# Scheduling blocks removed from the whole kernel, shallower weight prefetch, and a layer-1 query projection done in token halves

A Trainium2 kernel in Tile, reviewed for correctness before it was run.

## The reference

~~~python
import math
import jax, jax.numpy as jnp
from jax import lax
import numpy as np
D_MODEL = 1024
BATCH = 1
SEQ = 512
DEPTH = 2
CHUNK = 64
N_MIXERS = 2
MIX_WIDTH = D_MODEL // 2
SGU_CHUNK = 128
SGU_HEADS = 4
SGU_HEAD_DIM = MIX_WIDTH // SGU_HEADS
CONV_WIDTH = 3
N_MEM = 256
XA_HEADS = 4
XA_HEAD_DIM = MIX_WIDTH // XA_HEADS
N_EXPERTS = 16
N_GROUPS = 4
GROUP_SIZE = N_EXPERTS // N_GROUPS
TOP_K = 2
D_EXPERT = D_MODEL // 2
N_A = (DEPTH + 1) // 2
N_B = DEPTH // 2
ALPHA = (2 * DEPTH) ** 0.25
BETA = (8 * DEPTH) ** -0.25
LN_EPS = 1e-5
kernel_name = "hybrid_gmlp_shortconv_memxattn_grouped_moe"
def layer_norm(x, g, b):
    xf = x.astype(jnp.float32)
    mu = xf.mean(-1, keepdims=True)
    var = jnp.square(xf - mu).mean(-1, keepdims=True)
    y = (xf - mu) * lax.rsqrt(var + LN_EPS) * g.astype(jnp.float32) + b.astype(jnp.float32)
    return y.astype(x.dtype)
def spatial_gating(z, ln_g, ln_b, w_s, b_s):
    u, v = jnp.split(z, 2, axis=-1)
    v = layer_norm(v, ln_g, ln_b)
    bsz, seq, _ = v.shape
    v = v.reshape(bsz, seq // SGU_CHUNK, SGU_CHUNK, SGU_HEADS, SGU_HEAD_DIM)
    frame_chunk = jnp.arange(SGU_CHUNK) // CHUNK
    mask = frame_chunk[:, None] >= frame_chunk[None, :]
    w = jnp.where(mask[None], w_s, jnp.zeros_like(w_s))
    mixed = jnp.einsum('hij,bcjhd->bcihd', w, v) + b_s.T[None, None, :, :, None]
    return u * mixed.reshape(bsz, seq, MIX_WIDTH)
def short_conv_mixer(z, conv_w):
    bg, cg, xt = jnp.split(z, 3, axis=-1)
    h = cg * xt
    h = lax.conv_general_dilated(
        h, conv_w[:, None, :].astype(h.dtype), window_strides=(1,),
        padding=[(CONV_WIDTH - 1, 0)], dimension_numbers=('NWC', 'WIO', 'NWC'),
        feature_group_count=MIX_WIDTH)
    return bg * h
def memory_cross_attention(q, mem, w_kv):
    bsz, seq, _ = q.shape
    n_mem = mem.shape[1]
    k, v = jnp.split(mem @ w_kv, 2, axis=-1)
    q = q.reshape(bsz, seq, XA_HEADS, XA_HEAD_DIM)
    k = k.reshape(bsz, n_mem, XA_HEADS, XA_HEAD_DIM)
    v = v.reshape(bsz, n_mem, XA_HEADS, XA_HEAD_DIM)
    s = jnp.einsum('bshd,bmhd->bhsm', q, k).astype(jnp.float32) * (XA_HEAD_DIM ** -0.5)
    p = jax.nn.softmax(s, axis=-1).astype(v.dtype)
    o = jnp.einsum('bhsm,bmhd->bshd', p, v)
    return o.reshape(bsz, seq, MIX_WIDTH)
def grouped_moe(x, router_w, router_b, w_gate, w_up, w_down):
    bsz, seq, d = x.shape
    xt = x.reshape(-1, d)
    scores = jax.nn.sigmoid(jnp.dot(xt.astype(jnp.float32), router_w.astype(jnp.float32)))
    sel = scores + router_b.astype(jnp.float32)
    group_score = lax.top_k(sel.reshape(-1, N_GROUPS, GROUP_SIZE), TOP_K)[0].sum(-1)
    top_group = jnp.argmax(group_score, axis=-1)
    expert_group = jnp.arange(N_EXPERTS) // GROUP_SIZE
    in_group = expert_group[None, :] == top_group[:, None]
    _, idx = lax.top_k(jnp.where(in_group, sel, -jnp.inf), TOP_K)
    gate = jnp.take_along_axis(scores, idx, axis=-1)
    gate = gate / gate.sum(-1, keepdims=True)
    combine = jnp.einsum('tk,tke->te', gate,
                         jax.nn.one_hot(idx, N_EXPERTS, dtype=jnp.float32)).astype(x.dtype)
    out = jnp.zeros_like(xt)
    for e in range(N_EXPERTS):
        h = jax.nn.silu(xt @ w_gate[e]) * (xt @ w_up[e])
        out = out + combine[:, e:e + 1] * (h @ w_down[e])
    return out.reshape(bsz, seq, d)
def setup_inputs(seed: int = 0) -> dict:
    key = jax.random.key(seed)
    ks = jax.random.split(key, 20)
    d = D_MODEL
    def nrm(k, shape, scale):
        return jax.random.normal(k, shape, jnp.float32) * scale
    x = nrm(ks[0], (BATCH, SEQ, d), 1.0)
    mem = nrm(ks[1], (BATCH, N_MEM, d), 1.0)
    w_in_a = nrm(ks[2], (N_A, d, 3 * MIX_WIDTH), d ** -0.5)
    sgu_ln_g = 1.0 + nrm(ks[3], (N_A, MIX_WIDTH), 0.02)
    sgu_ln_b = nrm(ks[4], (N_A, MIX_WIDTH), 0.02)
    sgu_w = nrm(ks[5], (N_A, SGU_HEADS, SGU_CHUNK, SGU_CHUNK), SGU_CHUNK ** -0.5)
    sgu_b = 1.0 + nrm(ks[6], (N_A, SGU_HEADS, SGU_CHUNK), 0.02)
    w_in_b = nrm(ks[7], (N_B, d, 4 * MIX_WIDTH), d ** -0.5)
    conv_w = nrm(ks[8], (N_B, CONV_WIDTH, MIX_WIDTH), CONV_WIDTH ** -0.5)
    kv_scale = jnp.concatenate([jnp.ones((MIX_WIDTH,), jnp.float32),
                                jnp.full((MIX_WIDTH,), BETA, jnp.float32)]) * (d ** -0.5)
    w_kv = nrm(ks[9], (DEPTH, d, 2 * MIX_WIDTH), 1.0) * kv_scale
    w_out = nrm(ks[10], (DEPTH, 2 * MIX_WIDTH, d), BETA * (2 * MIX_WIDTH) ** -0.5)
    ln1_g = 1.0 + nrm(ks[11], (DEPTH, d), 0.02)
    ln1_b = nrm(ks[12], (DEPTH, d), 0.02)
    router_w = nrm(ks[13], (d, N_EXPERTS), d ** -0.5)
    router_b = nrm(ks[14], (N_EXPERTS,), 0.01)
    w_gate = nrm(ks[15], (DEPTH, N_EXPERTS, d, D_EXPERT), d ** -0.5)
    w_up = nrm(ks[16], (DEPTH, N_EXPERTS, d, D_EXPERT), d ** -0.5)
    w_down = nrm(ks[17], (DEPTH, N_EXPERTS, D_EXPERT, d), BETA * D_EXPERT ** -0.5)
    ln2_g = 1.0 + nrm(ks[18], (DEPTH, d), 0.02)
    ln2_b = nrm(ks[19], (DEPTH, d), 0.02)
    return {"x": x, "mem": mem, "w_in_a": w_in_a, "sgu_ln_g": sgu_ln_g, "sgu_ln_b": sgu_ln_b,
            "sgu_w": sgu_w, "sgu_b": sgu_b, "w_in_b": w_in_b, "conv_w": conv_w,
            "w_kv": w_kv, "w_out": w_out, "ln1_g": ln1_g, "ln1_b": ln1_b,
            "router_w": router_w, "router_b": router_b, "w_gate": w_gate, "w_up": w_up,
            "w_down": w_down, "ln2_g": ln2_g, "ln2_b": ln2_b}
def reference(x, mem, w_in_a, sgu_ln_g, sgu_ln_b, sgu_w, sgu_b, w_in_b, conv_w,
              w_kv, w_out, ln1_g, ln1_b, router_w, router_b, w_gate, w_up, w_down,
              ln2_g, ln2_b):
    for i in range(DEPTH):
        j = i // N_MIXERS
        if i % N_MIXERS == 0:
            z = x @ w_in_a[j]
            uv = jax.nn.gelu(z[..., :2 * MIX_WIDTH], approximate=False)
            tok = spatial_gating(uv, sgu_ln_g[j], sgu_ln_b[j], sgu_w[j], sgu_b[j])
            q = z[..., 2 * MIX_WIDTH:]
        else:
            z = x @ w_in_b[j]
            tok = short_conv_mixer(z[..., :3 * MIX_WIDTH], conv_w[j])
            q = z[..., 3 * MIX_WIDTH:]
        xa = memory_cross_attention(q, mem, w_kv[i])
        o = jnp.concatenate([tok, xa], axis=-1) @ w_out[i]
        x = layer_norm(ALPHA * x + o, ln1_g[i], ln1_b[i])
        f = grouped_moe(x, router_w, router_b, w_gate[i], w_up[i], w_down[i])
        x = layer_norm(ALPHA * x + f, ln2_g[i], ln2_b[i])
    return x
_drawn_inputs = setup_inputs
def setup_inputs(seed=0):
    import zlib
    import numpy as np
    out = dict(_drawn_inputs(seed))
    spreads = {}
    factors = {'sgu_ln_g': 6.394, 'sgu_ln_b': 3.727, 'sgu_b': 5.247}
    for name, (base, spread) in spreads.items():
        noise = np.random.default_rng([zlib.crc32(name.encode()), seed]).standard_normal(out[name].shape)
        drawn = base * np.exp(spread * noise) if base else spread * noise
        out[name] = __import__('jax').numpy.asarray(drawn.astype(out[name].dtype))
    for name, factor in factors.items():
        out[name] = (out[name] * factor).astype(out[name].dtype)
    return out
~~~

## The kernel before

This version deadlocked:

~~~text
DeadlockException: Deadlock detected!
Tile split_413_4940 (needed by I-4941, InstActivation from kernel.py::87) is waiting for a slot of tag 'pg2' of pool 'pages' (bufs=1); all of that tag's slots are held by split_392_4623.
Tile split_421_5157 (needed by I-5158, InstActivation from kernel.py::87) is waiting for a slot of tag 'pg15' of pool 'pages' (bufs=1); all of that tag's slots are held by kt_97_1672.
Tile split_422_5184 (needed by I-5185, InstActivation from kernel.py::87) is waiting for a slot of tag 'pg6' of pool 'pages' (bufs=1); all of that tag's slots are held by split_401_4666.
Tile split_424_5213 (needed by I-5214, InstActivation from kernel.py::87) is waiting for a slot of tag 'pg22' of pool 'pages' (bufs=1); all of that tag's slots are held by split_408_4855.
Tile split_425_5248 (needed by I-5249, InstActivation from kernel.py::87) is waiting for a slot of tag 'pg16' of pool 'pages' (bufs=1); all of that tag's slots are held by split_410_4884.
Tile split_427_5277 (needed by I-5278, InstActivation from kernel.py::87) is waiting for a slot of tag 'pg1' of pool 'pages' (bufs=1); all of that tag's slots are held by split_411_4911.
Tile split_432_5381 (needed by I-5382, InstActivation from kernel.py::87) is waiting for a slot of tag 'pg4' of pool 'pages' (bufs=1); all of that tag's slots are held by raw_407_4825.
[cut]
~~~

~~~python
import math
from contextlib import ExitStack
import concourse.bass as bass
import concourse.tile as tile
from concourse import mybir
from concourse._compat import with_exitstack
import concourse._compat as _compat
def _warn_once_fixed(msg, *args, **kwargs):
    pass
_compat.warn_once_per_call_stack = _warn_once_fixed
_compat.log.warn_once_per_call_stack = _warn_once_fixed
FT = mybir.dt.float32
FR = mybir.dt.float32r
BF = mybir.dt.bfloat16
I32 = mybir.dt.int32
AF = mybir.ActivationFunctionType
OP = mybir.AluOpType
AX = mybir.AxisListType
P = 128
D = 1024
KB = D // P
S = 512
NC = S // P
MW = 512
NMEM = 256
H = 4
E = 16
G = 4
FE = 512
ALPHA = 4.0 ** 0.25
EPS = 1e-5
SCALE = 128.0 ** -0.5
BIG = 3.0e38
N_PAGES = 24
SKIP = 1 << 20
@with_exitstack
def trunk(ctx, tc, x, mem, w_in_a, sgu_ln_g, sgu_ln_b, sgu_w, sgu_b, w_in_b, conv_w, w_kv, w_out,
          ln1_g, ln1_b, router_w, router_b, w_gate, w_up, w_down, ln2_g, ln2_b, out):
    nc = tc.nc
    vec, act, pool_e, pe, sp = nc.vector, nc.scalar, nc.gpsimd, nc.tensor, nc.sync
    consts = ctx.enter_context(tc.tile_pool(name="consts", bufs=1))
    small = ctx.enter_context(tc.tile_pool(name="small", bufs=2))
    pages = ctx.enter_context(tc.tile_pool(name="pages", bufs=1))
    psum = ctx.enter_context(tc.tile_pool(name="psum", bufs=1, space=bass.MemoryType.PSUM))
    dram = ctx.enter_context(tc.tile_pool(name="dram", bufs=1, space=bass.MemoryType.DRAM))
    free_pages = list(range(N_PAGES))
    held = {}
    uid = [0]
    def page(name, shape, dtype=FT):
        assert free_pages, f"no page for {name}; held: {sorted(v[1] for v in held.values())}"
        i = free_pages.pop(0)
        uid[0] += 1
        t = pages.tile(shape, dtype, name=f"{name}_{uid[0]}", tag=f"pg{i}", bufs=1)
        held[id(t)] = (i, name, t)
        return t
    def drop(*ts):
        for t in ts:
            free_pages.append(held.pop(id(t))[0])
    def acc(name="acc"):
        return psum.tile([P, 512], FT, name=name, tag="A", bufs=4)
    def bank(shape, name="bank"):
        return psum.tile(shape, FT, name=name, tag="B", bufs=3)
    def tiny(n, name):
        return psum.tile([P, n], FT, name=name, tag="R", bufs=1)
    class Stream:
        def __init__(self):
            self.todo, self.raw, self.ready = [], [], []
            self.keep, self.ahead, self.stop, self.sent = 0, 5, 0, 0
            self.hold, self.count, self.on_pool = False, 0, lambda n: False
            self.after = None
        def add(self, w, k0, n0):
            n = w.shape[1]
            self.todo.append(bass.AP(tensor=w.tensor, offset=w.offset + k0 * n + n0,
                                     ap=[[n, P], [P * n, 4], [1, 512]]))
        def fetch(self):
            self.sent += 1
            t = page("raw", [P, 4, 512])
            sp.dma_start(t, self.todo.pop(0))
            self.raw.append([t, 0])
        def split(self):
            r = self.raw[0]
            t, h = r
            g = page("split", [P, 2, 2, 512], FR)
            src = t[:, 2 * h:2 * h + 2]
            low = pool_e if self.on_pool(self.count) else vec
            with ExitStack() if self.after is None else tc.issue_after(self.after):
                act.activation(g[:, 0], src, AF.Copy)
            low.tensor_tensor(g[:, 1], src, g[:, 0], op=OP.subtract)
            self.count += 1
            self.ready.append(g)
            r[1] += 1
            if r[1] == 2:
                self.raw.pop(0)
                drop(t)
        def pump(self):
            while True:
                if not self.hold and len(self.ready) < self.ahead and self.raw and len(free_pages) > 0:
                    self.split()
                elif len(self.todo) > self.stop and len(free_pages) > self.keep + max(0, self.ahead - len(self.ready)):
                    self.fetch()
                else:
                    return
        def next(self):
            if not self.ready:
                self.pump()
            return self.ready.pop(0)
        def done(self, g):
            drop(g)
            self.pump()
    W = Stream()
    def mm3(o, a, b, start, stop):
        pe.matmul(o, a[0], b[0], start=start, stop=False)
        pe.matmul(o, a[0], b[1], start=False, stop=False)
        pe.matmul(o, a[1], b[0], start=False, stop=stop)
    def split_to(hi, lo, src):
        r = act.activation(hi, src, AF.Copy)
        vec.tensor_tensor(lo, src, hi, op=OP.subtract)
        return r
    block = ExitStack()
    block.enter_context(tc.block(schedule_with_timeline_sim=False))
    ident = consts.tile([P, P], FT, name="ident")
    onep = page("ones", [P, P])
    ones = onep[:, :]
    vec.memset(ones, 1.0)
    pool_e.affine_select(out=ident, in_=ones, pattern=[[-1, P]], base=0, channel_multiplier=1,
                         compare_op=OP.is_equal, fill=0.0)
    xs = [page("x", [P, 2, D]) for _ in range(2)]
    xrow = [xs[c // 2][:, c % 2, :] for c in range(NC)]
    memp = page("mem", [P, 2, D])
    def weights_kv(i):
        w = w_kv[i]
        for n in range(2):
            for k in range(2):
                W.add(w, k * 512, n * 512)
    def weights_cols(w, n):
        for k in range(2):
            W.add(w, k * 512, n * 512)
    def weights_out(i):
        w = w_out[i]
        for n in range(2):
            for k in (1, 0):
                W.add(w, k * 512, n * 512)
    weights_kv(0)
    sp.dma_start(memp, mem[0].rearrange("(m p) d -> p m d", p=P))
    W.fetch()
    W.fetch()
    for c in range(NC):
        xload = sp.dma_start(xrow[c], x[0, c * P:(c + 1) * P, :])
    W.fetch()
    tri = consts.tile([P, P], BF, name="tri")
    pool_e.affine_select(out=tri, in_=ones, pattern=[[1, P]], base=0, channel_multiplier=-1,
                         compare_op=OP.is_gt, fill=0.0)
    ones_b = consts.tile([P, P], BF, name="ones_b")
    vec.memset(ones_b, 1.0)
    slot1 = consts.tile([P, P], FT, name="slot1")
    pool_e.iota(slot1, pattern=[[1, P]], base=1, channel_multiplier=0, allow_small_or_imprecise_dtypes=True)
    before = consts.tile([P, 16], FT, name="before")
    pool_e.affine_select(out=before.rearrange("p (a b) -> p a b", a=4),
                         in_=ones[:, :16].rearrange("p (a b) -> p a b", a=4),
                         pattern=[[1, 4], [-1, 4]], base=0, channel_multiplier=0,
                         compare_op=OP.is_gt, fill=0.0)
    desc4 = consts.tile([P, G], FT, name="desc4")
    pool_e.iota(desc4, pattern=[[-1, G]], base=G, channel_multiplier=0, allow_small_or_imprecise_dtypes=True)
    drop(onep)
    row1 = small.tile([P, NC], FT, name="row1")
    pool_e.iota(row1, pattern=[[P, NC]], base=1, channel_multiplier=1, allow_small_or_imprecise_dtypes=True)
    tok = consts.tile([P, NC, E, 4], FR, name="tok")
    vec.tensor_copy(tok[:, :, :, 0:2], row1[:, :, None, None].to_broadcast([P, NC, E, 2]))
    thr = consts.tile([P, 3 * E], FT, name="thr")
    pool_e.iota(thr, pattern=[[0, E], [P, 3]], base=P, channel_multiplier=0, allow_small_or_imprecise_dtypes=True)
    eidx = consts.tile([1, 3 * E], I32, name="eidx")
    pool_e.iota(eidx, pattern=[[1, E], [0, 3]], base=0, channel_multiplier=0)
    def late_dma(dst, src):
        with tc.issue_after(xload.ins):
            sp.dma_start(dst, src)
    rw = consts.tile([P, KB, E], FT, name="rw")
    late_dma(rw, router_w.rearrange("(k p) e -> p k e", p=P))
    rb = consts.tile([P, E], FT, name="rb")
    late_dma(rb, bass.AP(tensor=router_b.tensor, offset=router_b.offset, ap=[[0, P], [1, E]]))
    cwr = consts.tile([12, P], FT, name="cwr")
    late_dma(cwr, conv_w.rearrange("o t (b p) -> (o t b) p", p=P))
    cw = consts.tile([P, 3, 4], FT, name="cw")
    sgu = page("sgu", [P, 3, H, P])
    sgw, sgb, sgt = sgu[:, 0], sgu[:, 1], sgu[:, 2]
    late_dma(sgw, bass.AP(tensor=sgu_w.tensor, offset=sgu_w.offset, ap=[[P, P], [P * P, H], [1, P]]))
    late_dma(sgb.rearrange("p h i -> p (h i)"),
                  bass.AP(tensor=sgu_b.tensor, offset=sgu_b.offset, ap=[[0, P], [1, H * P]]))
    x1d = [dram.tile([S, D], FT, name=f"x1d{i}") for i in range(2)]
    rd = [dram.tile([S, D], FT, name=f"rd{i}") for i in range(2)]
    def bcast_rows(dst, src):
        act.dma_start(dst, bass.AP(tensor=src.tensor, offset=src.offset, ap=[[0, P], [1, src.shape[-1]]]))
    def transposed(src, n, hi, lo, col):
        for q in range(n // 4):
            t = bank([P, 4, P], "tr")
            for k in range(4):
                pe.transpose(t[:, k, :], src[:, (4 * q + k) * P:(4 * q + k + 1) * P], ident)
            r = split_to(hi(q)[:, :, col:col + P], lo(q)[:, :, col:col + P], t)
        return r
    memh = page("memh", [P, KB, NMEM], FR)
    meml = page("meml", [P, KB, NMEM], FR)
    for m in range(2):
        last_mem = transposed(memp[:, m], KB, lambda q: memh[:, 4 * q:4 * q + 4], lambda q: meml[:, 4 * q:4 * q + 4], m * P)
    drop(memp)
    def keys_values():
        kt = page("kt", [P, 2, H, NMEM], FR)
        vt = page("vt", [P, 2, 2, MW], FR)
        a = [acc("ka") for _ in range(H)]
        for j in range(4):
            g = W.next()
            for kk in range(2):
                k = 2 * j + kk
                for h in range(H):
                    cs = slice(h * P, (h + 1) * P)
                    mm3(a[h][:, :NMEM], (g[:, 0, kk, cs], g[:, 1, kk, cs]), (memh[:, k, :], meml[:, k, :]),
                        k == 0, k == KB - 1)
            W.done(g)
        for h in range(H):
            split_to(kt[:, 0, h, :], kt[:, 1, h, :], a[h][:, :NMEM])
        a = [acc("va") for _ in range(2)]
        for j in range(4):
            g = W.next()
            for kk in range(2):
                k = 2 * j + kk
                for m in range(2):
                    ms = slice(m * P, (m + 1) * P)
                    mm3(a[m], (memh[:, k, ms], meml[:, k, ms]), (g[:, 0, kk, :], g[:, 1, kk, :]),
                        k == 0, k == KB - 1)
            W.done(g)
        for m in range(2):
            split_to(vt[:, 0, m, :], vt[:, 1, m, :], a[m])
        return kt, vt
    def x_transposed():
        xh = [page("xh", [P, 4, S], FR) for _ in range(2)]
        xl = [page("xl", [P, 4, S], FR) for _ in range(2)]
        return xh, xl
    def project_t(xh, xl):
        a = [acc("za") for _ in range(4)]
        for j in range(4):
            g = W.next()
            for kk in range(2):
                k = 2 * j + kk
                for b in range(4):
                    cs = slice(b * P, (b + 1) * P)
                    mm3(a[b], (g[:, 0, kk, cs], g[:, 1, kk, cs]), (xh[k // 4][:, k % 4, :], xl[k // 4][:, k % 4, :]),
                        k == 0, k == KB - 1)
            W.done(g)
        return a
    def project(xh, xl):
        a = [acc("zb") for _ in range(NC)]
        for j in range(4):
            g = W.next()
            for kk in range(2):
                k = 2 * j + kk
                for c in range(NC):
                    cs = slice(c * P, (c + 1) * P)
                    mm3(a[c], (xh[k // 4][:, k % 4, cs], xl[k // 4][:, k % 4, cs]), (g[:, 0, kk, :], g[:, 1, kk, :]),
                        k == 0, k == KB - 1)
            W.done(g)
        return a
    def softmax_scores(qh, ql, kt):
        pr = [page("p", [P, 2, H, NMEM]) for _ in range(2)]
        for c in range(NC):
            cs = slice(c * P, (c + 1) * P)
            pc = pr[c // 2][:, c % 2]
            for u in range(H // 2):
                s = bank([P, 2, NMEM], "sc")
                for v in range(2):
                    h = 2 * u + v
                    mm3(s[:, v, :], (qh[:, h, cs], ql[:, h, cs]), (kt[:, 0, h, :], kt[:, 1, h, :]), True, True)
                m = small.tile([P, 2], FT, name="smax")
                vec.tensor_reduce(m, s, axis=AX.X, op=OP.max)
                nm = small.tile([P, 2], FT, name="snm")
                vec.tensor_scalar(nm, m, -SCALE, None, op0=OP.mult)
                sm = small.tile([P, 2], FT, name="ssum")
                for v in range(2):
                    act.activation(pc[:, 2 * u + v, :], s[:, v, :], AF.Exp, bias=nm[:, v:v + 1], scale=SCALE,
                                   accum_out=sm[:, v:v + 1])
                rs = small.tile([P, 2], FT, name="srec")
                vec.reciprocal(rs, sm)
                for v in range(2):
                    r = pc[:, 2 * u + v, :]
                    vec.tensor_scalar(r, r, rs[:, v:v + 1], None, op0=OP.mult)
        return pr
    def attend(pr, vt, ch, cl):
        for h in range(H):
            pt = page("pt", [P, 2, 2, S], FR)
            for m in range(2):
                t = bank([P, S], "pt")
                for c in range(NC):
                    pe.transpose(t[:, c * P:(c + 1) * P], pr[c // 2][:, c % 2, h, m * P:(m + 1) * P], ident)
                split_to(pt[:, 0, m, :], pt[:, 1, m, :], t)
            o = acc("xa")
            hs = slice(h * P, (h + 1) * P)
            for m in range(2):
                mm3(o, (vt[:, 0, m, hs], vt[:, 1, m, hs]), (pt[:, 0, m, :], pt[:, 1, m, :]), m == 0, m == 1)
            drop(pt)
            split_to(ch[:, h, :], cl[:, h, :], o)
    def ln_params(g, b):
        t = page("ln", [P, 2, D])
        bcast_rows(t[:, 0], g)
        bcast_rows(t[:, 1], b)
        return t
    def norm(r, stats, g, b, nd):
        mv = small.tile([P, 2], FT, name="mv")
        vec.bn_aggr(mv, stats)
        ve = small.tile([P, 1], FT, name="ve")
        vec.tensor_scalar(ve, mv[:, 1:2], EPS, None, op0=OP.add)
        sd = small.tile([P, 1], FT, name="sd")
        act.activation(sd, ve, AF.Sqrt)
        vec.scalar_tensor_tensor(r, r, mv[:, 0:1], g, op0=OP.subtract, op1=OP.mult)
        rs = small.tile([P, 1], FT, name="rstd")
        vec.reciprocal(rs, sd)
        return vec.scalar_tensor_tensor(r, r, rs, b, op0=OP.mult, op1=OP.add)
    def project_out(i, ch, cl, lnp, after):
        st = [small.tile([P, 2, 6], FT, name=f"st{c}") for c in range(NC)]
        def half(c, n, o):
            r = xrow[c][:, n * 512:(n + 1) * 512]
            vec.scalar_tensor_tensor(r, r, ALPHA, o, op0=OP.mult, op1=OP.add)
            vec.bn_stats(st[c][:, n, :], r)
        order = [4, 5, 6, 7, 0, 1, 2, 3]
        def lhs(k, c):
            cs = slice(c * P, (c + 1) * P)
            return ch[k // 4][:, k % 4, cs], cl[k // 4][:, k % 4, cs]
        a = [acc("oa") for _ in range(NC)]
        for j in range(4):
            g = W.next()
            for kk in range(2):
                k = order[2 * j + kk]
                for c in range(NC):
                    mm3(a[c], lhs(k, c), (g[:, 0, kk, :], g[:, 1, kk, :]), 2 * j + kk == 0, 2 * j + kk == KB - 1)
            W.done(g)
        for c in range(NC):
            half(c, 0, a[c])
        gs = [W.next() for _ in range(4)]
        for c in range(NC):
            o = acc("oa")
            for j in range(KB):
                mm3(o, lhs(order[j], c), (gs[j // 2][:, 0, j % 2, :], gs[j // 2][:, 1, j % 2, :]), j == 0, j == KB - 1)
                if c == NC - 1 and j % 2:
                    W.done(gs[j // 2])
            half(c, 1, o)
            after(c, norm(xrow[c], st[c], lnp[:, 0], lnp[:, 1], D))
    posp = consts.tile([P, NC, E], FT, name="posp")
    flags = consts.tile([1, 3 * E], I32, name="flags")
    nover = consts.tile([1, 1], I32, name="nover")
    oh = consts.tile([P, NC, E], BF, name="oh")
    def logits(c, i, lg):
        pool_e.dma_start(x1d[i][c * P:(c + 1) * P, :], xrow[c])
        pool_e.dma_start(rd[i][c * P:(c + 1) * P, :], xrow[c])
        xt = page("x1t", [P, KB, P])
        for q in range(2):
            t = bank([P, 4, P], "rt")
            for k in range(4):
                pe.transpose(t[:, k, :], xrow[c][:, (4 * q + k) * P:(4 * q + k + 1) * P], ident)
            act.activation(xt[:, 4 * q:4 * q + 4], t, AF.Copy)
        for k in range(KB):
            pe.matmul(lg, xt[:, k, :], rw[:, k, :], start=(k == 0), stop=(k == KB - 1))
        drop(xt)
    def route(c0, n, lg, after):
        cs = slice(c0, c0 + n)
        def T(name, *shape, dt=FT):
            return small.tile([P, *shape], dt, name=f"r{n}_{name}", bufs=1)
        def ranks(v, g, name):
            sh = [P, g, 4, 4]
            vb = v[:, :, None, :].to_broadcast(sh)
            va = v[:, :, :, None].to_broadcast(sh)
            df, eq = T("df" + name, g, 4, 4), T("eq" + name, g, 4, 4)
            fl = lambda a: a.rearrange("p g a b -> p g (a b)")
            vec.tensor_tensor(df, vb, va, op=OP.subtract)
            vec.scalar_tensor_tensor(fl(eq), fl(df), 0.0, before[:, None, :].to_broadcast([P, g, 16]),
                                     op0=OP.is_equal, op1=OP.mult)
            vec.scalar_tensor_tensor(fl(df), fl(df), 0.0, fl(eq), op0=OP.is_gt, op1=OP.add)
            rk = T("rk" + name, g, 4)
            vec.tensor_reduce(rk, df, axis=AX.X, op=OP.add)
            return rk
        sc = T("sc", n, E)
        act.activation(sc, lg, AF.Sigmoid)
        sel = T("sel", n, E)
        with tc.issue_after(after.ins):
            vec.tensor_tensor(sel, sc, rb[:, None, :].to_broadcast([P, n, E]), op=OP.add)
        g4 = lambda a: a.rearrange("p n (g b) -> p (n g) b", g=G)
        rk = ranks(g4(sel), n * G, "e")
        top = T("top", n * G, 4)
        vec.scalar_tensor_tensor(top, rk, 2.0, g4(sel), op0=OP.is_lt, op1=OP.mult)
        gs = T("gs", n, G)
        vec.tensor_reduce(gs.rearrange("p n g -> p (n g)"), top, axis=AX.X, op=OP.add)
        gr = ranks(gs, n, "g").rearrange("p n g -> p (n g)")
        ing = T("ing", n * G)
        vec.tensor_scalar(ing, gr, 0.0, None, op0=OP.is_equal)
        ib = ing[:, :, None].to_broadcast([P, n * G, 4])
        vec.scalar_tensor_tensor(g4(oh[:, cs]), rk, 2.0, ib, op0=OP.is_lt, op1=OP.mult)
        pos = bank([P, n, E], "pos")
        for c in range(c0, c0 + n):
            for j in range(c):
                pe.matmul(pos[:, c - c0], ones_b, oh[:, j], start=(j == 0), stop=False)
            pe.matmul(pos[:, c - c0], tri, oh[:, c], start=(c == 0), stop=True)
        os = T("os", n, E)
        vec.tensor_tensor(os, oh[:, cs], sc, op=OP.mult)
        vec.scalar_tensor_tensor(posp[:, cs, :], pos, 1.0, oh[:, cs], op0=OP.add, op1=OP.mult)
        den = T("den", n)
        vec.tensor_reduce(den, os, axis=AX.X, op=OP.add)
        rec = T("rec", n)
        vec.reciprocal(rec, den)
        vec.scalar_tensor_tensor(os, os, 1.0 / ALPHA, rec[:, :, None].to_broadcast([P, n, E]), op0=OP.mult, op1=OP.mult)
        vec.tensor_copy(tok[:, cs, :, 2], os)
        vec.tensor_tensor(tok[:, cs, :, 3], os, tok[:, cs, :, 2], op=OP.subtract)
    def overflow():
        cnt = tiny(E, "cnt")
        for c in range(NC):
            pe.matmul(cnt, ones_b, oh[:, c], start=(c == 0), stop=(c == NC - 1))
        f = small.tile([1, E, 3], FT, name="ovf")
        vec.tensor_tensor(f, cnt[0:1, :, None].to_broadcast([1, E, 3]),
                          thr[0:1].rearrange("p (e j) -> p e j", j=3), op=OP.is_gt)
        no = small.tile([1, 1], FT, name="ovn")
        vec.tensor_reduce(no, f.rearrange("p e j -> p (e j)"), axis=AX.X, op=OP.add)
        vec.tensor_copy(flags, f.rearrange("p e j -> p (e j)"))
        vec.tensor_copy(nover, no)
    def table(pp, rhs):
        sel = small.tile([P, NC, P], FR, name="sel")
        for c in range(NC):
            vec.tensor_scalar(sel[:, c, :], slot1, pp[:, c:c + 1], None, op0=OP.is_equal)
        t = tiny(4, "tab")
        for c in range(NC):
            pe.matmul(t, sel[:, c, :], rhs[:, c, :], start=(c == 0), stop=(c == NC - 1))
        idx = small.tile([P, 1], I32, name="idx", bufs=5)
        vec.tensor_scalar(idx, t[:, 0:1], 1.0, None, op0=OP.subtract)
        gt = small.tile([P, 1], FT, name="gate", bufs=5)
        vec.tensor_reduce(gt, t[:, 2:4], axis=AX.X, op=OP.add)
        return idx, gt
    def experts(i, lnp, fill, after, stop):
        last = E - 1
        xg = page("xg", [P, 2, D])
        pool_e.memset(xg, 0.0)
        hy = page("h", [P, 4, FE])
        hp, y = hy[:, 0:2], hy[:, 2:4].rearrange("p a b -> p (a b)")
        xt = page("xgt", [P, 2, KB, P], FR)
        ht = page("ht", [P, 2, FE // P, P], FR)
        tabs = {}
        def scatter(e):
            pool_e.indirect_dma_start(out=rd[i], out_offset=bass.IndirectOffsetOnAxis(ap=tabs[e][0], axis=0),
                                      in_=y, in_offset=None, bounds_check=S - 1, oob_is_err=False, compute_op=OP.add)
        def gather(e):
            if e not in tabs:
                tabs[e] = table(posp[:, :, e], tok[:, :, e, :])
            pool_e.indirect_dma_start(out=xg[:, e % 2], out_offset=None, in_=x1d[i],
                                      in_offset=bass.IndirectOffsetOnAxis(ap=tabs[e][0], axis=0),
                                      bounds_check=S - 1, oob_is_err=False)
        def xtrans(e):
            for q in range(2):
                t = bank([P, 4, P], "xt")
                for k in range(4):
                    pe.transpose(t[:, k, :], xg[:, e % 2, (4 * q + k) * P:(4 * q + k + 1) * P], ident)
                split_to(xt[:, 0, 4 * q:4 * q + 4, :], xt[:, 1, 4 * q:4 * q + 4, :], t)
        def gate_up(e, between=None):
            a = [acc("ga"), acc("ua")]
            for half in range(2):
                if half and between is not None:
                    between()
                for u in range(2):
                    for j in range(2):
                        g = W.next()
                        for kk in range(2):
                            k = 4 * half + 2 * j + kk
                            mm3(a[u], (xt[:, 0, k, :], xt[:, 1, k, :]), (g[:, 0, kk, :], g[:, 1, kk, :]),
                                k == 0, k == KB - 1)
                        W.done(g)
            act.activation(hp[:, 0, :], a[0], AF.Silu)
            vec.tensor_tensor(hp[:, 1, :], hp[:, 0, :], a[1], op=OP.mult)
        def htrans(e):
            t = bank([P, FE // P, P], "htr")
            for k in range(FE // P):
                pe.transpose(t[:, k, :], hp[:, 1, k * P:(k + 1) * P], ident)
            split_to(ht[:, 0], ht[:, 1], t)
        def down(e, evict):
            for n in range(2):
                o = acc("ya")
                for j in range(2):
                    g = W.next()
                    for kk in range(2):
                        k = 2 * j + kk
                        mm3(o, (ht[:, 0, k, :], ht[:, 1, k, :]), (g[:, 0, kk, :], g[:, 1, kk, :]), k == 0, k == 3)
                    W.done(g)
                evict(n, o)
        def scaled(e):
            return lambda n, o: act.activation(y[:, n * 512:(n + 1) * 512], o, AF.Copy, scale=tabs[e][1])
        gather(0)
        gather(1)
        fill()
        yield
        more(i, hy)
        W.keep = 1
        W.pump()
        W.on_pool = lambda n: False
        xtrans(0)
        for e in range(E):
            gate_up(e, (lambda: (down(last - 1, scaled(last - 1)), scatter(last - 1))) if e == last else None)
            if e + 1 < E:
                xtrans(e + 1)
            if e + 2 < E:
                gather(e + 2)
            if 0 < e < last:
                down(e - 1, scaled(e - 1))
                scatter(e - 1)
            if e == last - 3:
                W.keep = 6
                W.stop = stop
            if e == last:
                drop(xt, xg)
                selp = page("selt", [P, 2, NC, P], FT)
                for c in range(NC):
                    vec.tensor_scalar(selp[:, 0, c, :], slot1, posp[:, c, last:last + 1], None, op0=OP.is_equal)
                t = bank([P, NC, P], "selt")
                for c in range(NC):
                    pe.transpose(t[:, c, :], selp[:, 0, c, :], ident)
                selt = page("selr", [P, NC, P], FR)
                vec.tensor_copy(selt, t)
                drop(selp)
                xs[:] = [page("x", [P, 2, D]) for _ in range(2)]
                xrow[:] = [xs[c // 2][:, c % 2, :] for c in range(NC)]
                for c in range(NC):
                    sp.dma_start(xrow[c], rd[i][c * P:(c + 1) * P, :])
                lnp = lnp()
                act.activation(lnp[:, 0], lnp[:, 0], AF.Copy, scale=ALPHA)
            htrans(e)
        yp = page("yp", [P, 2, 2, 512], FR)
        def parts(n, o):
            act.activation(yp[:, 0, n], o, AF.Copy, scale=tabs[last][1])
            vec.scalar_tensor_tensor(yp[:, 1, n], o, tabs[last][1], yp[:, 0, n], op0=OP.mult, op1=OP.subtract)
        W.stop = 0
        W.on_pool = lambda n: n % 2 == 0
        down(last, parts)
        drop(hy, ht)
        for c in range(NC):
            st = small.tile([P, 2, 6], FT, name="st2")
            r = [acc("ra") for _ in range(2)]
            for n in range(2):
                pe.matmul(r[n], ident, xrow[c][:, n * 512:(n + 1) * 512], start=True, stop=False)
                pe.matmul(r[n], selt[:, c, :], yp[:, 0, n], start=False, stop=False)
                pe.matmul(r[n], selt[:, c, :], yp[:, 1, n], start=False, stop=True)
                vec.bn_stats(st[:, n, :], r[n])
            mv = small.tile([P, 2], FT, name="mv")
            vec.bn_aggr(mv, st)
            ve = small.tile([P, 1], FT, name="ve")
            vec.tensor_scalar(ve, mv[:, 1:2], ALPHA ** 2, EPS, op0=OP.mult, op1=OP.add)
            sd = small.tile([P, 1], FT, name="sd")
            act.activation(sd, ve, AF.Sqrt)
            for n in range(2):
                ns = slice(n * 512, (n + 1) * 512)
                vec.scalar_tensor_tensor(xrow[c][:, ns], r[n], mv[:, 0:1], lnp[:, 0, ns], op0=OP.subtract, op1=OP.mult)
            rs = small.tile([P, 1], FT, name="rstd")
            vec.reciprocal(rs, sd)
            if c in (0, 1, 2):
                act.activation(xrow[c], xrow[c], AF.Copy, scale=rs)
                pool_e.tensor_tensor(xrow[c], xrow[c], lnp[:, 1], op=OP.add)
            else:
                vec.scalar_tensor_tensor(xrow[c], xrow[c], rs, lnp[:, 1], op0=OP.mult, op1=OP.add)
            after(c)
        drop(yp, selt, lnp)
    def more(i, hy):
        n = nc.values_load(nover[0:1, 0:1], min_val=0, max_val=3 * E, skip_runtime_bounds_check_because="a sum of flags")
        bufs = [page("mx", [P, 4, 512]), hy, page("mx", [P, 4, 512])]
        with tc.If(n > 0):
            with tc.For_i(0, 3 * E, 1) as it:
                f = nc.values_load(flags[0:1, bass.ds(it, 1)], min_val=0, max_val=1,
                                   skip_runtime_bounds_check_because="a flag")
                with tc.If(f > 0):
                    e = nc.values_load(eidx[0:1, bass.ds(it, 1)], min_val=0, max_val=E - 1,
                                       skip_runtime_bounds_check_because="an expert's number")
                    pp = small.tile([P, NC], FT, name="mpp")
                    vec.tensor_copy(pp, posp[:, :, bass.ds(e, 1)].rearrange("p c o -> p (c o)"))
                    th = small.tile([P, 1], FT, name="mth")
                    vec.tensor_copy(th, thr[:, bass.ds(it, 1)])
                    vec.tensor_scalar(pp, pp, th, None, op0=OP.subtract)
                    rhs = small.tile([P, NC, 4], FR, name="mrhs")
                    vec.tensor_copy(rhs, tok[:, :, bass.ds(e, 1), :].rearrange("p c o t -> p c (o t)"))
                    idx, gt = table(pp, rhs)
                    xg = bufs[0][:, 0:2].rearrange("p a b -> p (a b)")
                    vec.memset(xg, 0.0)
                    pool_e.indirect_dma_start(out=xg, out_offset=None, in_=x1d[i],
                                              in_offset=bass.IndirectOffsetOnAxis(ap=idx, axis=0),
                                              bounds_check=S - 1, oob_is_err=False)
                    xt = bufs[0][:, 2:4].rearrange("p a b -> p (a b)")
                    for q in range(2):
                        t = bank([P, 4, P], "mxt")
                        for k in range(4):
                            pe.transpose(t[:, k, :], xg[:, (4 * q + k) * P:(4 * q + k + 1) * P], ident)
                        vec.tensor_copy(xt[:, q * 512:(q + 1) * 512], t.rearrange("p k s -> p (k s)"))
                    a = [acc("mg"), acc("mu")]
                    for u, w in enumerate((w_gate, w_up)):
                        for half in range(2):
                            wt = bufs[2]
                            sp.dma_start(wt, w[i, bass.ds(e, 1), half * 512:(half + 1) * 512, :]
                                         .rearrange("o (k p) n -> p (o k) n", p=P))
                            for k in range(4):
                                kk = 4 * half + k
                                pe.matmul(a[u], xt[:, kk * P:(kk + 1) * P], wt[:, k, :], start=(kk == 0),
                                          stop=(kk == KB - 1))
                    h = bufs[1]
                    act.activation(h[:, 0], a[0], AF.Silu)
                    vec.tensor_tensor(h[:, 1], h[:, 0], a[1], op=OP.mult)
                    t = bank([P, 4, P], "mht")
                    for k in range(4):
                        pe.transpose(t[:, k, :], h[:, 1, k * P:(k + 1) * P], ident)
                    vec.tensor_copy(h[:, 2].rearrange("p (k s) -> p k s", s=P), t)
                    y = bufs[0][:, 0:2].rearrange("p a b -> p (a b)")
                    for m in range(2):
                        wt = bufs[2]
                        sp.dma_start(wt, w_down[i, bass.ds(e, 1), :, m * 512:(m + 1) * 512]
                                     .rearrange("o (k p) n -> p (o k) n", p=P))
                        o = acc("my")
                        for k in range(4):
                            pe.matmul(o, h[:, 2, k * P:(k + 1) * P], wt[:, k, :], start=(k == 0), stop=(k == 3))
                        act.activation(y[:, m * 512:(m + 1) * 512], o, AF.Copy, scale=gt)
                    pool_e.indirect_dma_start(out=rd[i], out_offset=bass.IndirectOffsetOnAxis(ap=idx, axis=0),
                                              in_=y, in_offset=None, bounds_check=S - 1, oob_is_err=False,
                                              compute_op=OP.add)
        drop(bufs[0], bufs[2])
    def moe_weights(i, first):
        def gu(e, k):
            W.add(w_gate[i, e], k * 512, 0)
            W.add(w_up[i, e], k * 512, 0)
        def dn(e):
            for n in range(2):
                W.add(w_down[i, e], 0, n * 512)
        first()
        for e in range(E):
            gu(e, 0)
            if e == E - 1:
                dn(e - 1)
            gu(e, 1)
            if 0 < e < E - 1:
                dn(e - 1)
        dn(E - 1)
    wa, wb = w_in_a[0], w_in_b[0]
    for n in (2, 1, 0):
        weights_cols(wa, n)
    weights_out(0)
    moe_weights(0, lambda: weights_kv(1))
    stop = -len(W.todo) - W.sent
    for n in (3, 1, 2, 0):
        weights_cols(wb, n)
    weights_out(1)
    moe_weights(1, lambda: None)
    stop += len(W.todo) + W.sent
    def mixer_end(i, ch, cl, lnp):
        lg = [tiny(3 * E, "lg"), None]
        def after(c, normed):
            if c == 0:
                W.on_pool = lambda n: True
            if c == NC - 1:
                lg[1] = bank([P, E], "lg3")
                lg.append(normed)
            logits(c, i, lg[1] if c == NC - 1 else lg[0][:, c * E:(c + 1) * E])
        project_out(i, ch, cl, lnp, after)
        drop(lnp, *ch, *cl)
        route(0, 3, lg[0].rearrange("p (n e) -> p n e", e=E), lg[2])
        route(3, 1, lg[1].rearrange("p (n e) -> p n e", e=E), lg[2])
        overflow()
        drop(*xs)
    W.keep = 8
    W.after = last_mem.ins
    W.pump()
    W.after = None
    kt, vt = keys_values()
    xh, xl = x_transposed()
    for c in range(NC):
        transposed(xrow[c], KB, lambda q: xh[q], lambda q: xl[q], c * P)
    sg = page("sgln", [P, 2, MW])
    bcast_rows(sg[:, 0], sgu_ln_g[0])
    bcast_rows(sg[:, 1], sgu_ln_b[0])
    t = bank([P, 12], "cwt")
    pe.transpose(t, cwr, ident[:12, :12])
    act.activation(cw.rearrange("p t b -> p (t b)"), t, AF.Copy)
    t = bank([P, H, P], "sgt")
    for h in range(H):
        pe.transpose(t[:, h, :], sgw[:, h, :], ident)
    act.activation(sgt[0:64], t[0:64], AF.Copy)
    act.activation(sgt[64:P, :, 64:], t[64:P, :, 64:], AF.Copy)
    vec.memset(sgt[64:P, :, 0:64], 0.0)
    W.keep = 4
    a = project_t(xh, xl)
    qh, ql = page("qh", [P, H, S], FR), page("ql", [P, H, S], FR)
    for h in range(H):
        split_to(qh[:, h, :], ql[:, h, :], a[h])
    pr = softmax_scores(qh, ql, kt)
    drop(qh, ql, kt)
    W.keep = 3
    a = project(xh, xl)
    vp = page("v", [P, NC, MW])
    sts = small.tile([P, NC, 6], FT, name="vst")
    for c in range(NC):
        act.activation(vp[:, c, :], a[c], AF.Gelu)
        vec.bn_stats(sts[:, c, :], vp[:, c, :])
    a = project_t(xh, xl)
    up_ = page("u", [P, H, S])
    for h in range(H):
        act.activation(up_[:, h, :], a[h], AF.Gelu)
    drop(*xh, *xl)
    W.keep = 5
    for c in range(NC):
        norm(vp[:, c, :], sts[:, c, :], sg[:, 0], sg[:, 1], MW)
    drop(sg)
    ch = [page("ch", [P, 4, S], FR) for _ in range(2)]
    cl = [page("cl", [P, 4, S], FR) for _ in range(2)]
    attend(pr, vt, ch[1], cl[1])
    drop(vt, *pr)
    tp = page("tokp", [P, H, S])
    for h in range(H):
        o = acc("mx")
        for c in range(NC):
            pe.matmul(o[:, c * P:(c + 1) * P], vp[:, c, h * P:(h + 1) * P], sgt[:, h, :], start=True, stop=True)
        vec.tensor_tensor(tp[:, h, :].rearrange("p (c i) -> p c i", i=P), o.rearrange("p (c i) -> p c i", i=P),
                          sgb[:, h:h + 1, :].to_broadcast([P, NC, P]), op=OP.add)
        vec.tensor_tensor(tp[:, h, :], tp[:, h, :], up_[:, h, :], op=OP.mult)
        split_to(ch[0][:, h, :], cl[0][:, h, :], tp[:, h, :])
    drop(vp, up_, tp, sgu)
    lnp = ln_params(ln1_g[0], ln1_b[0])
    W.keep = 3
    mixer_end(0, ch, cl, lnp)
    kv1 = []
    W.keep = 8
    W.pump()
    W.keep = 3
    def fill0():
        kv1.append(keys_values())
        drop(memh, meml)
    xhl = []
    def next_x(c):
        if c == 0:
            xhl.append(x_transposed())
        xh, xl = xhl[0]
        transposed(xrow[c], KB, lambda q: xh[q], lambda q: xl[q], c * P)
    moe = experts(0, lambda: ln_params(ln2_g[0], ln2_b[0]), fill0, next_x, stop)
    next(moe)
    block.close()
    next(moe, None)
    kt, vt = kv1[0]
    xh, xl = xhl[0]
    with tc.block(schedule_with_timeline_sim=False):
        W.keep = 5
        W.on_pool = lambda n: False
        W.pump()
        a = project_t(xh, xl)
        qh, ql = page("qh", [P, H, S], FR), page("ql", [P, H, S], FR)
        for h in range(H):
            split_to(qh[:, h, :], ql[:, h, :], a[h])
        pr = softmax_scores(qh, ql, kt)
        drop(qh, ql, kt)
        W.keep = 3
        cgp = page("cg", [P, H, S])
        a = project_t(xh, xl)
        for h in range(H):
            act.activation(cgp[:, h, :], a[h], AF.Copy)
        a = project_t(xh, xl)
        cv = page("conv", [P, H, S])
        for h in range(H):
            vec.tensor_tensor(cgp[:, h, :], cgp[:, h, :], a[h], op=OP.mult)
            vec.tensor_scalar(cv[:, h, :], cgp[:, h, :], cw[:, 2, h:h + 1], None, op0=OP.mult)
            vec.scalar_tensor_tensor(cv[:, h, 1:], cgp[:, h, :S - 1], cw[:, 1, h:h + 1], cv[:, h, 1:], op0=OP.mult, op1=OP.add)
            vec.scalar_tensor_tensor(cv[:, h, 2:], cgp[:, h, :S - 2], cw[:, 0, h:h + 1], cv[:, h, 2:], op0=OP.mult, op1=OP.add)
        drop(cgp)
        a = project_t(xh, xl)
        for h in range(H):
            vec.tensor_tensor(cv[:, h, :], cv[:, h, :], a[h], op=OP.mult)
        drop(*xh, *xl)
        ch = [page("ch", [P, 4, S], FR) for _ in range(2)]
        cl = [page("cl", [P, 4, S], FR) for _ in range(2)]
        for h in range(H):
            split_to(ch[0][:, h, :], cl[0][:, h, :], cv[:, h, :])
        attend(pr, vt, ch[1], cl[1])
        drop(vt, cv, *pr)
        lnp = ln_params(ln1_g[1], ln1_b[1])
        W.keep = 3
        mixer_end(1, ch, cl, lnp)
        W.keep = 6
        W.pump()
        def store(c):
            (sp if c % 2 else act).dma_start(out[0, c * P:(c + 1) * P, :], xrow[c])
        moe = experts(1, lambda: ln_params(ln2_g[1], ln2_b[1]), lambda: None, store, 0)
        next(moe)
    next(moe, None)
_INS = ["x", "mem", "w_in_a", "sgu_ln_g", "sgu_ln_b", "sgu_w", "sgu_b", "w_in_b", "conv_w", "w_kv", "w_out",
        "ln1_g", "ln1_b", "router_w", "router_b", "w_gate", "w_up", "w_down", "ln2_g", "ln2_b"]
_OUTS = [((1, 512, 1024), "float32")]
def kernel(**inputs):
    import numpy as _np
    import concourse.bacc as _bacc
    import concourse.tile as _tile
    from concourse import mybir as _mybir
    from concourse.bass_utils import run_bass_kernel_spmd as _run
    nc = _bacc.Bacc("TRN2", target_bir_lowering=False, num_devices=1)
    arrays, args = {}, []
    for name in _INS:
        a = _np.ascontiguousarray(inputs[name])
        arrays[f"in_{name}_dram"] = a
        args.append(nc.dram_tensor(f"in_{name}_dram", a.shape, _mybir.dt.from_np(a.dtype), kind="ExternalInput").ap())
    for i, (shape, dtype) in enumerate(_OUTS):
        dt = _mybir.dt.from_np(_np.dtype(dtype))
        args.append(nc.dram_tensor(f"out_{i}_dram", shape, dt, kind="ExternalOutput").ap())
    with _tile.TileContext(nc) as tc:
        trunk(tc, *args)
    r = _run(nc, [arrays], core_ids=[0])
    return r.results[0]["out_0_dram"]
~~~

## The change

The kernel goes back to one default Tile schedule: both `tc.block(schedule_with_timeline_sim=False)` regions go, and `experts` becomes a plain function with no `yield`. The weight stream keeps four split pages ahead instead of five. Layer 1's query projection becomes `project_halves`, which holds all four weight splits and accumulates tokens 0–255 before tokens 256–511. The first half can then start while the last chunks of layer 0's closing norm are still being transposed.

~~~diff
--- before.py
+++ after.py
@@ -64,9 +64,9 @@
         return psum.tile([P, n], FT, name=name, tag="R", bufs=1)
     class Stream:
         def __init__(self):
             self.todo, self.raw, self.ready = [], [], []
-            self.keep, self.ahead, self.stop, self.sent = 0, 5, 0, 0
+            self.keep, self.ahead, self.stop, self.sent = 0, 4, 0, 0
             self.hold, self.count, self.on_pool = False, 0, lambda n: False
             self.after = None
         def add(self, w, k0, n0):
             n = w.shape[1]
@@ -115,10 +115,8 @@
     def split_to(hi, lo, src):
         r = act.activation(hi, src, AF.Copy)
         vec.tensor_tensor(lo, src, hi, op=OP.subtract)
         return r
-    block = ExitStack()
-    block.enter_context(tc.block(schedule_with_timeline_sim=False))
     ident = consts.tile([P, P], FT, name="ident")
     onep = page("ones", [P, P])
     ones = onep[:, :]
     vec.memset(ones, 1.0)
@@ -243,8 +241,23 @@
                     cs = slice(b * P, (b + 1) * P)
                     mm3(a[b], (g[:, 0, kk, cs], g[:, 1, kk, cs]), (xh[k // 4][:, k % 4, :], xl[k // 4][:, k % 4, :]),
                         k == 0, k == KB - 1)
             W.done(g)
+        return a
+    def project_halves(xh, xl):
+        a = [acc("zh") for _ in range(4)]
+        gs = [W.next() for _ in range(4)]
+        for half in range(2):
+            ts = slice(half * 256, half * 256 + 256)
+            for j, g in enumerate(gs):
+                for kk in range(2):
+                    k = 2 * j + kk
+                    for b in range(4):
+                        cs = slice(b * P, (b + 1) * P)
+                        mm3(a[b][:, ts], (g[:, 0, kk, cs], g[:, 1, kk, cs]),
+                            (xh[k // 4][:, k % 4, ts], xl[k // 4][:, k % 4, ts]), k == 0, k == KB - 1)
+                if half:
+                    W.done(g)
         return a
     def project(xh, xl):
         a = [acc("zb") for _ in range(NC)]
         for j in range(4):
@@ -485,9 +498,8 @@
             return lambda n, o: act.activation(y[:, n * 512:(n + 1) * 512], o, AF.Copy, scale=tabs[e][1])
         gather(0)
         gather(1)
         fill()
-        yield
         more(i, hy)
         W.keep = 1
         W.pump()
         W.on_pool = lambda n: False
@@ -641,23 +653,8 @@
         weights_cols(wb, n)
     weights_out(1)
     moe_weights(1, lambda: None)
     stop += len(W.todo) + W.sent
-    def mixer_end(i, ch, cl, lnp):
-        lg = [tiny(3 * E, "lg"), None]
-        def after(c, normed):
-            if c == 0:
-                W.on_pool = lambda n: True
-            if c == NC - 1:
-                lg[1] = bank([P, E], "lg3")
-                lg.append(normed)
-            logits(c, i, lg[1] if c == NC - 1 else lg[0][:, c * E:(c + 1) * E])
-        project_out(i, ch, cl, lnp, after)
-        drop(lnp, *ch, *cl)
-        route(0, 3, lg[0].rearrange("p (n e) -> p n e", e=E), lg[2])
-        route(3, 1, lg[1].rearrange("p (n e) -> p n e", e=E), lg[2])
-        overflow()
-        drop(*xs)
     W.keep = 8
     W.after = last_mem.ins
     W.pump()
     W.after = None
@@ -715,8 +712,23 @@
         split_to(ch[0][:, h, :], cl[0][:, h, :], tp[:, h, :])
     drop(vp, up_, tp, sgu)
     lnp = ln_params(ln1_g[0], ln1_b[0])
     W.keep = 3
+    def mixer_end(i, ch, cl, lnp):
+        lg = [tiny(3 * E, "lg"), None]
+        def after(c, normed):
+            if c == 0:
+                W.on_pool = lambda n: True
+            if c == NC - 1:
+                lg[1] = bank([P, E], "lg3")
+                lg.append(normed)
+            logits(c, i, lg[1] if c == NC - 1 else lg[0][:, c * E:(c + 1) * E])
+        project_out(i, ch, cl, lnp, after)
+        drop(lnp, *ch, *cl)
+        route(0, 3, lg[0].rearrange("p (n e) -> p n e", e=E), lg[2])
+        route(3, 1, lg[1].rearrange("p (n e) -> p n e", e=E), lg[2])
+        overflow()
+        drop(*xs)
     mixer_end(0, ch, cl, lnp)
     kv1 = []
     W.keep = 8
     W.pump()
@@ -729,57 +741,51 @@
         if c == 0:
             xhl.append(x_transposed())
         xh, xl = xhl[0]
         transposed(xrow[c], KB, lambda q: xh[q], lambda q: xl[q], c * P)
-    moe = experts(0, lambda: ln_params(ln2_g[0], ln2_b[0]), fill0, next_x, stop)
-    next(moe)
-    block.close()
-    next(moe, None)
+    experts(0, lambda: ln_params(ln2_g[0], ln2_b[0]), fill0, next_x, stop)
     kt, vt = kv1[0]
     xh, xl = xhl[0]
-    with tc.block(schedule_with_timeline_sim=False):
-        W.keep = 5
-        W.on_pool = lambda n: False
-        W.pump()
-        a = project_t(xh, xl)
-        qh, ql = page("qh", [P, H, S], FR), page("ql", [P, H, S], FR)
-        for h in range(H):
-            split_to(qh[:, h, :], ql[:, h, :], a[h])
-        pr = softmax_scores(qh, ql, kt)
-        drop(qh, ql, kt)
-        W.keep = 3
-        cgp = page("cg", [P, H, S])
-        a = project_t(xh, xl)
-        for h in range(H):
-            act.activation(cgp[:, h, :], a[h], AF.Copy)
-        a = project_t(xh, xl)
-        cv = page("conv", [P, H, S])
-        for h in range(H):
-            vec.tensor_tensor(cgp[:, h, :], cgp[:, h, :], a[h], op=OP.mult)
-            vec.tensor_scalar(cv[:, h, :], cgp[:, h, :], cw[:, 2, h:h + 1], None, op0=OP.mult)
-            vec.scalar_tensor_tensor(cv[:, h, 1:], cgp[:, h, :S - 1], cw[:, 1, h:h + 1], cv[:, h, 1:], op0=OP.mult, op1=OP.add)
-            vec.scalar_tensor_tensor(cv[:, h, 2:], cgp[:, h, :S - 2], cw[:, 0, h:h + 1], cv[:, h, 2:], op0=OP.mult, op1=OP.add)
-        drop(cgp)
-        a = project_t(xh, xl)
-        for h in range(H):
-            vec.tensor_tensor(cv[:, h, :], cv[:, h, :], a[h], op=OP.mult)
-        drop(*xh, *xl)
-        ch = [page("ch", [P, 4, S], FR) for _ in range(2)]
-        cl = [page("cl", [P, 4, S], FR) for _ in range(2)]
-        for h in range(H):
-            split_to(ch[0][:, h, :], cl[0][:, h, :], cv[:, h, :])
-        attend(pr, vt, ch[1], cl[1])
-        drop(vt, cv, *pr)
-        lnp = ln_params(ln1_g[1], ln1_b[1])
-        W.keep = 3
-        mixer_end(1, ch, cl, lnp)
-        W.keep = 6
-        W.pump()
-        def store(c):
-            (sp if c % 2 else act).dma_start(out[0, c * P:(c + 1) * P, :], xrow[c])
-        moe = experts(1, lambda: ln_params(ln2_g[1], ln2_b[1]), lambda: None, store, 0)
-        next(moe)
-    next(moe, None)
+    W.keep = 5
+    W.on_pool = lambda n: False
+    W.pump()
+    a = project_halves(xh, xl)
+    qh, ql = page("qh", [P, H, S], FR), page("ql", [P, H, S], FR)
+    for h in range(H):
+        split_to(qh[:, h, :], ql[:, h, :], a[h])
+    pr = softmax_scores(qh, ql, kt)
+    drop(qh, ql, kt)
+    W.keep = 3
+    cgp = page("cg", [P, H, S])
+    a = project_t(xh, xl)
+    for h in range(H):
+        act.activation(cgp[:, h, :], a[h], AF.Copy)
+    a = project_t(xh, xl)
+    cv = page("conv", [P, H, S])
+    for h in range(H):
+        vec.tensor_tensor(cgp[:, h, :], cgp[:, h, :], a[h], op=OP.mult)
+        vec.tensor_scalar(cv[:, h, :], cgp[:, h, :], cw[:, 2, h:h + 1], None, op0=OP.mult)
+        vec.scalar_tensor_tensor(cv[:, h, 1:], cgp[:, h, :S - 1], cw[:, 1, h:h + 1], cv[:, h, 1:], op0=OP.mult, op1=OP.add)
+        vec.scalar_tensor_tensor(cv[:, h, 2:], cgp[:, h, :S - 2], cw[:, 0, h:h + 1], cv[:, h, 2:], op0=OP.mult, op1=OP.add)
+    drop(cgp)
+    a = project_t(xh, xl)
+    for h in range(H):
+        vec.tensor_tensor(cv[:, h, :], cv[:, h, :], a[h], op=OP.mult)
+    drop(*xh, *xl)
+    ch = [page("ch", [P, 4, S], FR) for _ in range(2)]
+    cl = [page("cl", [P, 4, S], FR) for _ in range(2)]
+    for h in range(H):
+        split_to(ch[0][:, h, :], cl[0][:, h, :], cv[:, h, :])
+    attend(pr, vt, ch[1], cl[1])
+    drop(vt, cv, *pr)
+    lnp = ln_params(ln1_g[1], ln1_b[1])
+    W.keep = 3
+    mixer_end(1, ch, cl, lnp)
+    W.keep = 6
+    W.pump()
+    def store(c):
+        (sp if c % 2 else act).dma_start(out[0, c * P:(c + 1) * P, :], xrow[c])
+    experts(1, lambda: ln_params(ln2_g[1], ln2_b[1]), lambda: None, store, 0)
 _INS = ["x", "mem", "w_in_a", "sgu_ln_g", "sgu_ln_b", "sgu_w", "sgu_b", "w_in_b", "conv_w", "w_kv", "w_out",
         "ln1_g", "ln1_b", "router_w", "router_b", "w_gate", "w_up", "w_down", "ln2_g", "ln2_b"]
 _OUTS = [((1, 512, 1024), "float32")]
 def kernel(**inputs):
~~~

## The check

The check is the build for the chip, then a run in the instruction-level simulator with its race detector on. The run must end, and the outputs must be finite and agree with the reference within bounds. The ways it can end:

A. it passes
B. a data race: two accesses to the same memory (SBUF, PSUM or DRAM) that nothing orders, a PSUM bank conflict among them
C. a semaphore race: a wait that different increments can meet, or an increment or clear that is not ordered with a wait and can change what the wait sees
D. deadlock or hang: instructions wait on each other for ever, whether the build finds the cycle, the simulator stops, or the run times out
E. NaN or inf turns up in an output or on the way
F. wrong values: finite, but they differ from the reference by more than the check allows
G. a read of memory that was never written or still holds another tile's data, or an access out of bounds
H. the build refuses the kernel: no space, an operand or instruction that the hardware rules do not allow, or a check of the builder such as low-precision accumulation
I. the chip stops the program with an error

## The review, before the run

**Slots and the earlier deadlock.** Some holders shown in the message (`kt_97`, `split_392`, `split_401`) appear to be pages allocated before the second block and last read inside it. The waiters appear to be splits allocated inside it. That fits pages of an outer scope not being given back within the block. With both blocks gone, every `drop` follows the last traced use, so each slot wait points backwards in code order and no cycle can close. The only remaining scoped region is `more`. Its two `mx` pages are dropped after the region, and `hy` lives on past it.

**`experts` as a function.** Its only `yield` is removed, so both direct calls run the body. No `next(moe)` or `block.close()` is left.

**Page count around `project_halves`.** This is the main new risk, because four `W.next()` calls run without a `W.done`.
- Before `down(last, parts)`, nine pages are held (kt, vt, selt, two x, lnp, yp, hy, ht), plus four ready splits. That leaves 11 free.
- With `keep=6` and `ahead=4`, the four `done` calls end with 4 ready, 5 raw and 6 free.
- `drop(hy, ht)` gives 8 free, `x_transposed` takes 4, and `drop(yp, selt, lnp)` leaves 7.
- `W.keep = 5; W.pump()` fetches two more, giving 4 ready, 7 raw and 5 free. The four `next` calls therefore find exactly four splits.
- In the second half, the first `done` gives 6 free, and four splits (two raws returned) leave 4. The later `done` calls bring it back to 5 free.
- qh and ql leave 3 and the two `p` pages leave 1. `drop(qh, ql, kt)` gives 4, then `cg` takes one. No assertion fires and no empty pop occurs.

**Other places with `ahead=4`.** The tightest point in layer 0 is `softmax_scores`, where free pages reach 0 after both `p` pages but not below. The four `next` calls in `project_out` also find four ready splits.

**PSUM groups in `project_halves`.** Each `a[b]` is one bank holding two groups, columns 0–255 and then 256–511. The second group's `start` clears written-bits over the whole 2 KiB bank but keeps the data, as the Trainium skill's PSUM page states. The first group already has all its 24 matmuls by then, so nothing accumulates on the cleared columns.

The danger would be a second-half start moved ahead of an unfinished first half. Both halves write the same PSUM tile and bank, and Tile orders same-bank accesses within a tensor. `softmax_scores` (`s[:, v, :]`) and `pos` already put successive groups in one bank in this way.

**PSUM slots.** Tag A has 4 buffers. The four `zh` tiles follow the `ra` tiles of chunks 2 and 3, whose readers do not depend on `zh`. The transposes of chunks 2 and 3 use tag B. There is no cycle.

**Operands and order.** `k = 2 * j + kk` matches the stream order of `weights_cols(wb, 3)`. The slices are [128,128] stationary and [128,256] moving, the same widths as in `keys_values`. Dtypes are unchanged, and `xh`/`xl` columns for a half are written by chunks 2·half and 2·half+1. `split_to` reads a bank only after both halves have filled it.

**Lifetime of `gs`.** Each page is dropped in the second half, after its last matmul is traced, so a later split in that page waits for those reads.

**Stream bookkeeping.** `stop` is 8+4+96 = 108 layer-1 fetches, so layer 0 holds back exactly those until `W.stop = 0`.

**Small tiles.** `idx` and `gate` have 5 buffers against at most four live experts. DRAM traffic through `x1d` and `rd` is untouched and tracked by Tile.

**Numerics.** The products and the order over k are the same per output column, so rounding and routing do not move.

**Least trusted place.** This is `project_halves`: four splits held at once, and two accumulation groups per bank. Both hold up by the counts above. What remains is the default scheduler's behaviour around the `more` region.

Chances: A 0.81, B 0.02, C 0.01, D 0.07, E 0.01, F 0.04, G 0.01, H 0.02, I 0.01.

Forecast: A

## The result

The version passed the check.

## Why

**Slot waits.** In the deadlocked version the name counters fix the code order. `kt_97` was created before `split_421`, and the later split waits for `pg15`, which `kt_97` holds.

`keys_values` runs twice, and fewer than 97 pages can exist at its first call. So `kt_97` is layer 1's, made in `fill0` before `block.close()`. Its last read is in `softmax_scores`, inside the second `tc.block`.

In the passing version both blocks are gone. `drop(qh, ql, kt)` follows the last traced read and hands the page on within one scope, and this version builds and runs to the end. The other changes came in the same edit: `ahead` from 5 to 4, `project_halves`, and a plain `experts`. The runs do not isolate which of them was needed.

**Pages around `project_halves`.** `gs = [W.next() for _ in range(4)]` takes four splits with no `done`. After `W.keep = 5` and `W.pump()` there are 4 ready, 7 raw, 5 free and 8 other pages, which makes 24. The second half ends with 5 free again. `qh` and `ql` leave 3, and the two `p` pages leave 1.

With `W.keep = 3` there, the count would be 1 before the first `p` page and 0 after it, so `assert free_pages` would stop the build at the second (not run). Without `if half:`, the second `W.done(g)` for the same `g` would look up a key already taken by `held.pop(id(t))` (not run).

**Two groups in one bank.** `for half in range(2)` is the outer loop, so columns 0–255 of `a[b]` finish all 24 matmuls before columns 256–511 issue their start. The Trainium skill's page on PSUM says such a start clears the written-bits of the whole 2 KiB bank in the written quadrants and leaves the data. Nothing more is added to the first half, so nothing is lost.

Swapping the loops, so that both halves ran inside each `k`, would let the second start clear the first half's bits. On a chip, its products from `k == 0` would then be overwritten at `k == 1` (not run).

**PSUM slots.** The four `zh` tiles share tag `A` with the `ra` tiles. Two `ra` tiles per chunk put chunks 2 and 3 directly in front of them. The readers of those, `vec.bn_stats` and `vec.scalar_tensor_tensor`, need nothing from `zh`, so no cycle closes.

**Scatters.** A token belongs to two experts, so accumulating scatters can hit one row of `rd[i]`. All go through `out=rd[i]`, one tracked tile, and the race detector found no race on this run.

**Weight order.** `stop` counts 8 + 4 + 96 = 108 fetches for layer 1. `W.stop = stop` holds them back until `W.stop = 0`, and the `add` order matches the `next` order. One missing `weights_cols` would shift every later weight by a projection (not run).

**Not settled.** The earlier version never ran, so this single pass carries all the numerical evidence. Nothing printed shows whether the inputs gave an expert more than 128 tokens, so the body of `more` may not have executed. Whether the halves overlap the closing norm as intended is a timing matter, and no timing is shown.

## On a chip

The Trainium skill's page on ScalarE gives generation budgets of 40 ULP for sigmoid and 65536 for sqrt. Routing compares `sel`, the sigmoid scores plus the bias `rb`, and its group sums by exact tests on differences (`op0=OP.is_gt`, `op0=OP.is_equal`), so a near-tie could choose another expert than the reference. No chip run is shown.

## The review in hindsight

The forecast was right. The step that decided it was the page count through `W.keep = 5; W.pump()`: it found exactly four ready splits for the four `next` calls and one spare page after the `p` pages. The written-bit argument closed the other new risk by noting that the first group had finished before the second start.

One step is weaker than it reads: "every `drop` follows the last traced use, so each slot wait points backwards in code order and no cycle can close." The deadlocked version had the same drop discipline, and in every printed pair the waiter was created after the holder, so this property did not separate the two versions. The weight lay on the removal of the blocks, which the review rightly hedged with "appear to be" and "fits". It could have pinned `kt_97` by counting: `keys_values` runs only twice, and its first call comes far too early for number 97.

The layer 0 remark that free pages "reach 0 … but not below" is stated without its numbers.

## What to carry to other kernels

When a change makes a loop hold several buffers before releasing any, count the ready, pending and free ones at entry, at the first release and at the next allocations.
When two accumulation groups share a PSUM bank and quadrant, check that the first has issued its last matmul before the second issues its start.
After a slot deadlock, use the creation order of holder and waiter to see which scope each belongs to; code order alone may not tell the failing version from the working one.
